# A change to a kernel

A Trainium2 kernel in Tile. Each change is traced through the code before it is run; then its result is given, and at the end why.

## The inputs

From the reference program:

~~~python
D_MODEL = 1024
BATCH = 1
SEQ = 512
DEPTH = 1
DEC_BATCH = 1
DEC_SEQ = 64
PAST_LEN = 1024
CHUNK = 64
D_MIX = D_MODEL
N_HEADS = 8
HEAD_DIM = 64
ATTN_DIM = N_HEADS * HEAD_DIM
IDX_HEADS = 8
IDX_DIM = 64
TOPK_MAX = 256
CONV_DIM = D_MIX - ATTN_DIM
CONV_WIDTH = 31
D_FF = 4 * D_MODEL
Q_BLOCK = CHUNK
EPS = 1e-6
NEG_INF = -1e30
PROJ_SIZES = (ATTN_DIM, ATTN_DIM, ATTN_DIM, IDX_HEADS * IDX_DIM, IDX_DIM, IDX_HEADS, CONV_DIM, CONV_DIM)
PROJ_DIM = int(sum(PROJ_SIZES))
PROJ_SPLITS = tuple(int(v) for v in np.cumsum(PROJ_SIZES)[:-1])
kernel_name = "hybrid_dsa_conformer_stream_step"
_drawn_inputs = setup_inputs
def setup_inputs(seed: int = 0) -> dict:
    key = jax.random.key(seed)
    ks = jax.random.split(key, 24)
    nrm = lambda k, shape, scale: jax.random.normal(k, shape, jnp.float32) * scale
    return {
        "x_prompt": nrm(ks[0], (BATCH, SEQ, D_MODEL), 1.0),
        "x_sample": nrm(ks[1], (DEC_BATCH, DEC_SEQ, D_MODEL), 1.0),
        "c_prompt": nrm(ks[2], (BATCH, D_MODEL), 1.0),
        "c_sample": nrm(ks[3], (DEC_BATCH, D_MODEL), 1.0),
        "cache_k": nrm(ks[4], (DEPTH, DEC_BATCH, PAST_LEN, N_HEADS, HEAD_DIM), 1.0),
        "cache_v": nrm(ks[5], (DEPTH, DEC_BATCH, PAST_LEN, N_HEADS, HEAD_DIM), 1.0),
        "cache_kidx": nrm(ks[6], (DEPTH, DEC_BATCH, PAST_LEN, IDX_DIM), 1.0),
        "state_conv": nrm(ks[7], (DEPTH, DEC_BATCH, CONV_WIDTH - 1, CONV_DIM), 0.5),
        "w_ada": nrm(ks[8], (DEPTH, D_MODEL, 6 * D_MODEL), 0.5 * D_MODEL ** -0.5),
        "b_ada": nrm(ks[9], (DEPTH, 6 * D_MODEL), 0.02),
        "norm1_g": 1.0 + nrm(ks[10], (DEPTH, D_MODEL), 0.02),
        "w_in": nrm(ks[11], (DEPTH, D_MODEL, PROJ_DIM), D_MODEL ** -0.5),
        "conv_w": nrm(ks[12], (DEPTH, CONV_WIDTH, CONV_DIM), CONV_WIDTH ** -0.5),
        "conv_b": nrm(ks[13], (DEPTH, CONV_DIM), 0.02),
        "conv_ln_g": 1.0 + nrm(ks[14], (DEPTH, CONV_DIM), 0.02),
        "conv_ln_b": nrm(ks[15], (DEPTH, CONV_DIM), 0.02),
        "w_out": nrm(ks[16], (DEPTH, D_MIX, D_MODEL), D_MIX ** -0.5),
        "norm2_g": 1.0 + nrm(ks[17], (DEPTH, D_MODEL), 0.02),
        "w_ff1": nrm(ks[18], (DEPTH, D_MODEL, D_FF), D_MODEL ** -0.5),
        "w_ff2": nrm(ks[19], (DEPTH, D_FF, D_MODEL), D_FF ** -0.5),
        "final_g": 1.0 + nrm(ks[20], (D_MODEL,), 0.02),
    }
def setup_inputs(seed=0):
    import zlib
    import numpy as np
    out = dict(_drawn_inputs(seed))
    spreads = {}
    factors = {'cache_k': 3.119,
     'norm1_g': 2.803,
     'conv_b': 8.0,
     'conv_ln_g': 26.945,
     'conv_ln_b': 25.196,
     'norm2_g': 6.245,
     'final_g': 8.379}
    for name, (base, spread) in spreads.items():
        noise = np.random.default_rng([zlib.crc32(name.encode()), seed]).standard_normal(out[name].shape)
        drawn = base * np.exp(spread * noise) if base else spread * noise
        out[name] = __import__('jax').numpy.asarray(drawn.astype(out[name].dtype))
    for name, factor in factors.items():
        out[name] = (out[name] * factor).astype(out[name].dtype)
    return out
~~~

## The kernel

This version passes the check below. Parts that the changes do not touch are left out, as marked.

~~~python
from contextlib import ExitStack
import concourse.bass as bass
import concourse.tile as tile
from concourse import mybir
from concourse._compat import with_exitstack
FT = mybir.dt.float32
FR = mybir.dt.float32r
BF = mybir.dt.bfloat16
I32 = mybir.dt.int32
AF = mybir.ActivationFunctionType
OP = mybir.AluOpType
AX = mybir.AxisListType
D = 1024
NK = 8
SEQ, SAMP = 512, 64
TOK = SEQ + SAMP
HALF = TOK // 2
JS = (slice(0, HALF), slice(HALF, TOK))
LS = (slice(0, 320), slice(320, TOK))
LT = ((0, 128), (128, 128), (256, 64), (320, 128), (448, 128))
SEGS = (((0, HALF, 0),), ((0, SEQ - HALF, 0), (SEQ - HALF, HALF, 1)))
PAST = 1024
KEYS = PAST + SAMP
KH = KEYS // 2
CH = ((0, 512), (512, 1024), (1024, KEYS))
NKEY = (128, 256, 384, 512)
TOPS = 256
FF = 4096
NP_ = 4
KP = FF // 128 // NP_
W = 31
ADA = 10
VEC, PEC = (0, 3), (1, 2)
P = dict(PRW=30, TPE=5, CS0=43, KYW=5, TAP=2, T0=20, IDX=2, TKS=12, ATT=4, SMP=6, MOD=21, CPW=15, MODL=6, S0=4, KEYW=5, TAPW=8, SCW=14, MODW=20, QIW=6, CSW=16, TKW=9, TK2=2, TKP=2, ATW=6, SMW=6, TT=3, CN1=8, CN2=21, CN3=8, RT=3, CNW=17)
HALO = W - 1
UW = HALO + SEQ + HALO + SAMP
CW = UW - HALO
CT = CW // 3
RW = CT + 28
EPS = 1e-6
NEG = -1e30
SENT = -3e38
FMAX = 3.4028234663852886e38
BIG = 1e33
SLOPES = [2.0 ** -(h + 1) for h in range(8)]
C_Q, C_K, C_V, C_QI, C_KI, C_GA, C_GB = 0, 512, 1024, 1536, 2048, 2120, 2632
WI_SCALE = 0.3535533845424652 * 0.125
SH1, SC1, G1, SH2, SC2, G2 = range(6)
R_B, R_G1, R_G2, R_CB, R_LG, R_LB, R_N = 0, 48, 56, 64, 68, 72, 76
A, B, S = slice(0, 64), slice(64, 128), slice(SEQ, TOK)
def f(ap):
    return ap.bitcast(FT)
def pump(g, n):
    for _ in range(n):
        next(g, None)
def chain(*gs):
    for g in gs:
        yield from g
@with_exitstack
def step_kernel(ctx: ExitStack, tc: tile.TileContext, io):
    nc = tc.nc
    act, dve, pool, pe = nc.scalar, nc.vector, nc.gpsimd, nc.tensor
    def new_pool(stack, name, bufs=1):
        return stack.enter_context(tc.tile_pool(name=name, bufs=bufs, reuse_waits="tile"))
    cst = new_pool(ctx, "cst")
    wgt = new_pool(ctx, "wgt", 2)
    med = new_pool(ctx, "med", 8)
    sml = new_pool(ctx, "sml", 8)
    big = new_pool(ctx, "big", 13)
    ps = ctx.enter_context(tc.tile_pool(name="ps", bufs=1, space=bass.MemoryType.PSUM))
    def mt(shape, dt, name, tag="m", bufs=2):
        return med.tile(shape, dt, name=name, tag=tag, bufs=bufs)
    def bank(tag, bufs):
        return ps.tile([128, 512], FT, name="ps_" + tag, tag=tag, bufs=bufs)
    def p_acc():
        return bank("acc", 3)
    def p_lg():
        return bank("lg", 2)
    def p_tp():
        return bank("tp", 2)
    def p_av():
        return bank("av", 1)
    def copy_to(eng, out, in_, scale=None):
        if eng is act:
            act.activation(out, in_, AF.Copy, scale=1.0 if scale is None else scale)
        elif eng is pool:
            pool.tensor_scalar(out, in_, 1.0, 1.0, op0=OP.mult, op1=OP.mult)
        elif scale is None:
            eng.tensor_copy(out, in_)
        else:
            eng.tensor_scalar(out, in_, scale, None, op0=OP.mult)
    def sub(eng, out, a, b):
        eng.tensor_tensor(out, a, b, op=OP.subtract)
    x_p, x_s = io["x_prompt"][0], io["x_sample"][0]
    w_ada, w_in, w_out = io["w_ada"][0], io["w_in"][0], io["w_out"][0]
    w_ff1, w_ff2 = io["w_ff1"][0], io["w_ff2"][0]
    def xtile(i):
        return (x_p[128 * i:128 * i + 128], 128) if i < 4 else (x_s, SAMP)
    start = ExitStack()
    stp = new_pool(start, "start")
    rows = stp.tile([128, 128], FT, name="rows")
    crow = stp.tile([16, 128], FT, name="crow")
    for s, ap in enumerate((io["c_prompt"], io["c_sample"])):
        nc.sync.dma_start(crow[8 * s:8 * s + 8, :], ap.rearrange("o (n c) -> (o n) c", c=128))
    parts = [(R_B, io["b_ada"]), (R_G1, io["norm1_g"]),
             (R_G2, io["norm2_g"]), (R_CB, io["conv_b"]), (R_LG, io["conv_ln_g"]), (R_LB, io["conv_ln_b"])]
    xt = []
    for i in range(5):
        src, n = xtile(i)
        t = stp.tile([128, D], FT, name=f"xtok{i}")
        nc.sync.dma_start(t[:n], src)
        xt.append((t, n))
        for r, ap in parts[2 * i:2 * i + 2]:
            k = ap.shape[1] // 128
            nc.sync.dma_start(rows[r:r + k, :], ap.rearrange("o (n c) -> (o n) c", c=128))
    BLOCKS = ((0, 2), (2, 2), (4, 2), (6, 1), (7, 1))
    def load_block(b):
        f0, nf = BLOCKS[b]
        tiles = []
        for v in range(2):
            for kh in range(2):
                t = stp.tile([128, 4, 256], FT, name="ada", tag="ada", bufs=ADA)[:, :, :128 * nf]
                c0 = 1024 * v + 128 * f0
                nc.sync.dma_start(t, w_ada[512 * kh:512 * kh + 512, c0:c0 + 128 * nf].rearrange("(k p) c -> p k c", p=128))
                tiles.append(t)
        return tiles
    wraw = {}
    def load_w(name, src, r0, c0, n=128):
        raw = wgt.tile([128, NK, 128], FT, name="wraw", tag="wraw", bufs=3)
        nc.sync.dma_start(raw[:, :, :n], src[r0:r0 + 1024, c0:c0 + n].rearrange("(k p) c -> p k c", p=128))
        wraw[name] = (raw, n)
    def split_w(name, hi=None, lo=None, eng=pool):
        raw, n = wraw.pop(name)
        if hi is None:
            hi = wgt.tile([128, NK, 128], FR, name="whi", tag="whi", bufs=2)
            lo = wgt.tile([128, NK, 128], FR, name="wlo", tag="wlo", bufs=2)
        copy_to(act, hi[:, :, :n], raw[:, :, :n])
        sub(eng, lo[:, :, :n], raw[:, :, :n], f(hi[:, :, :n]))
        return hi, lo, n
    small = stp.tile([128, 2, 512], FT, name="small")
    pool.memset(small[:, 0], 0.0)
    pool.memset(small[:64, 1], 0.0)
    ada = [load_block(0)]
    load_w("ki", w_in, 0, C_KI, 72)
    for s in range(4):
        n = 8 if s < 3 else 7
        nc.sync.dma_start(small[32 * s:32 * s + n, 0], io["conv_w"][0][s:s + 4 * n - 3:4])
    nc.sync.dma_start(small[:W, 1], io["conv_w"][0])
    nc.sync.dma_start(small[32:32 + HALO, 1], io["state_conv"][0, 0])
    load_w("gb0", w_in, 0, C_GB)
    ada.append(load_block(1))
    load_w("ga0", w_in, 0, C_GA)
    for b in (2, 3, 4):
        ada.append(load_block(b))
    begin = ExitStack()
    begin.enter_context(tc.manual_schedule(engines={mybir.EngineType.PE, mybir.EngineType.Activation, mybir.EngineType.DVE}))
    ident = cst.tile([128, 128], FT, name="ident")
    par = cst.tile([128, 128], FT, name="par")
    ones = cst.tile([128, 128], FT, name="ones")
    onec = cst.tile([128, 128], FT, name="onec")
    eps = cst.tile([128, 1], FT, name="eps")
    jp = stp.tile([128, 128], FT, name="jp")
    pool.iota(jp, pattern=[[1, 128]], base=0, channel_multiplier=-1, allow_small_or_imprecise_dtypes=True)
    dve.tensor_scalar(ident, jp, 0.0, None, op0=OP.is_equal)
    pa = mt([128, 128], FT, "pa")
    dve.tensor_scalar(pa, jp, 64.0, None, op0=OP.is_equal)
    dve.tensor_scalar(par, jp, -64.0, None, op0=OP.is_equal)
    dve.tensor_tensor(par, par, pa, op=OP.add)
    dve.tensor_tensor(par, par, ident, op=OP.add)
    pool.memset(ones, 1.0)
    pool.memset(onec, 1.0 / 512.0)
    pool.memset(eps, EPS)
    cs = cst.tile([128, NK, 32], FT, name="cs")
    pool.memset(cs, 0.0)
    cols = cst.tile([128, 128], FT, name="cols")
    def columns():
        t = p_tp()
        pe.transpose(t[:, :16], crow, ident[:16, :16])
        for s in range(2):
            act.activation(cs[:, :, s], t[:, 8 * s:8 * s + 8], AF.Silu)
        t = p_tp()
        pe.transpose(t[:, :R_N], rows[:R_N, :], ident[:R_N, :R_N])
        copy_to(dve, cols[:, :R_N], t[:, :R_N])
    mod = cst.tile([128, 6, 2, 8], FT, name="mod")
    sel = cst.tile([128, 2, 2], FT, name="sel")
    iv = ident.rearrange("p (v h x) -> p v h x", h=2, x=32)
    dve.tensor_tensor(sel, iv[:, :, 0, 0:2], iv[:, :, 1, 0:2], op=OP.add)
    def mod_steps(g, f0, nf, operand):
        w = 128 * nf
        t = p_tp()
        for kk in range(4):
            for v in range(2):
                for kh in range(2):
                    r = 32 * (2 * v + kh)
                    pe.matmul(t[r:r + 32, :w], lhsT=cs[:, 4 * kh + kk, :], rhs=operand(v, kh, kk),
                              start=kk == 0, stop=kk == 3, tile_position=(0, r))
        m = mt([128, 512], FT, "modrow", "mr", 1)
        copy_to(act, m[:, :w], t[:, :w])
        yield P["MODL"]
        t = p_tp()
        for c in range(nf):
            pe.matmul(t[:, 4 * c:4 * c + 4], lhsT=m[:, 128 * c:128 * c + 128], rhs=sel, start=True, stop=True)
        r = slice(f0, f0 + nf)
        src = t[:, :4 * nf].rearrange("p (c v s) -> p v s c", v=2, s=2)
        def both(c0):
            return cols[:, None, c0:c0 + nf].to_broadcast([128, 2, nf])
# ... lines 207 to 211 left out
    ssq = cst.tile([128, 8], FT, name="ssq")
    hat = stp.tile([128, NK, TOK], FT, name="hat")
    def rms(i):
        t, n = xt[i]
        junk = mt([128, D], BF, "junk")
        r = ssq[:n, i:i + 1]
        act.activation(junk[:n], t[:n], AF.Square, accum_out=r)
        act.activation(r, r, AF.Sqrt, bias=eps[:n], scale=1.0 / D)
        dve.reciprocal(r, r)
        dve.tensor_scalar(t[:n], t[:n], r, None, op0=OP.mult)
    def turn_in(i):
        t, n = xt[i]
        for b in range(2):
            p = p_lg() if b else p_acc()
            for c in range(4):
                k = 4 * b + c
                pe.transpose(p[:, n * c:n * c + n], t[:n, 128 * k:128 * k + 128], ident[:n, :n])
            copy_to(act if b else dve, hat[:, 4 * b:4 * b + 4, 128 * i:128 * i + n],
                    p[:, :4 * n].rearrange("p (k c) -> p k c", k=4))
    hT = []
    def modulate(k):
        h = big.tile([128, 2, TOK], FR, name="h", tag="b")
        full = mt([128, TOK], FT, "hfull")
        for s, r in ((0, slice(0, SEQ)), (1, S)):
            a, b = mod[:, SC1, s, k:k + 1], mod[:, SH1, s, k:k + 1]
            act.activation(h[:, 0, r], hat[:, k, r], AF.Identity, scale=a, bias=b)
            dve.tensor_scalar(full[:, r], hat[:, k, r], a, b, op0=OP.mult, op1=OP.add)
        sub(dve, h[:, 1, :], full, f(h[:, 0, :]))
        hT.append(h)
    def mm3(out, w, src, cs_, first, last):
        hi, lo = w
        pe.matmul(out, lhsT=hi, rhs=src[:, 0, cs_], start=first, stop=False)
        pe.matmul(out, lhsT=hi, rhs=src[:, 1, cs_], start=False, stop=False)
        pe.matmul(out, lhsT=lo, rhs=src[:, 0, cs_], start=False, stop=last)
    behind = [None]
    raws, ready, side, flags = [], [], [], set()
    def w_cols(c0):
        return w_in[:, c0:c0 + 128].rearrange("(k p) c -> p k c", p=128)
    def w_rows(hf, mm):
        return w_out[512 * hf:512 * hf + 512, 256 * mm:256 * mm + 256].rearrange("(k p) c -> p k c", p=128)
    def f_rows(src, r0, c0):
        return src[r0:r0 + 1024, c0:c0 + 128].rearrange("(k p) c -> p k c", p=128)
# ... lines 254 to 263 left out
    def fetch():
        if order:
            raw = wgt.tile([128, 1024], FT, name="wraw", tag="wraw", bufs=3)
            src = order.pop(0)
            nc.sync.dma_start(raw.rearrange("p (k c) -> p k c", k=src.shape[1]), src)
            raws.append(raw)
    def split():
        if raws:
            raw = raws.pop(0)
            hi, lo = stay.pop(0)() if len(stay) > len(raws) + len(order) else [
                wgt.tile([128, 1024], FR, name=nm, tag=nm, bufs=2) for nm in ("whi", "wlo")]
            for c in (slice(0, 512), slice(512, 1024)):
                copy_to(act, hi[:, c], raw[:, c])
                behind[0] = pool.tensor_tensor(lo[:, c], raw[:, c], f(hi[:, c]), op=OP.subtract).ins
            ready.append((hi, lo))
    def take():
        fetch()
        w = ready.pop(0)
        split()
        return w
    def spawn(g, wait=1):
        side.append([wait, g])
    def tick():
        for e in list(side):
            e[0] -= 1
            if e[0] <= 0:
                try:
                    e[0] = next(e[1]) or 1
                except StopIteration:
                    side.remove(e)
    def until(cond):
        while not cond():
            tick()
    def mtile(evac):
        hi, lo = take()
        for j in range(2):
            t = p_acc()
            for k in range(NK):
                c = slice(128 * k, 128 * k + 128)
                mm3(t[:, :HALF], (hi[:, c], lo[:, c]), hT[k], JS[j], k == 0, k == NK - 1)
                tick()
            evac(j, t[:, :HALF], JS[j])
    def evac_stack(dst, scale):
        def go(j, p, cs_):
            copy_to(act, dst[A, 0, cs_], p[A], scale)
            copy_to(act, dst[B, 1, cs_], p[B], scale)
            for o, s, hi in ((dst[B, 0, cs_], A, dst[A, 0, cs_]), (dst[A, 1, cs_], B, dst[B, 1, cs_])):
                if scale is None:
                    sub(dve, o, p[s], f(hi))
                else:
                    dve.scalar_tensor_tensor(o, p[s], scale, f(hi), op0=OP.mult, op1=OP.subtract)
        return go
    kiw = mt([128, TOK], FT, "kiw")
    kip = big.tile([128, 2, TOK], FR, name="kip", tag="b")
    def evac_ki(j, p, cs_):
        copy_to(dve, kiw[:72, cs_], p[:72])
        copy_to(act, kip[A, 0, cs_], p[A])
        copy_to(act, kip[B, 0, cs_], p[A])
        sub(dve, kip[A, 1, cs_], p[A], f(kip[A, 0, cs_]))
        sub(dve, kip[B, 1, cs_], p[A], f(kip[A, 0, cs_]))
    banks = []
    fw = {}
    def first_w(m, eng):
        hl = [stp.tile([128, NK, 128], FR, name=f"fw{m}{z}") for z in range(2)]
        fw[m] = split_w(("ki", "gb0", "ga0")[m], *hl, eng=eng)
    def front(b):
        f0, nf = BLOCKS[b]
        g = mod_steps(0, f0, nf, lambda v, kh, kk: ada[b][2 * v + kh][:, kk, :])
        next(g)
        yield
        pump(g, 1)
        for k in range(f0, f0 + nf):
            modulate(k)
            yield
    def products(k, *ms):
        h = hT[k]
        for i in ((0, 1), (2,)):
            for m in ms:
                hi, lo, n = fw[m]
                for j in range(2):
                    t = banks[2 * m + j][:n, :HALF]
                    for z in i:
                        w, x = ((hi, 0), (lo, 0), (hi, 1))[z]
                        pe.matmul(t, lhsT=w[:, k, :n], rhs=h[:, x, JS[j]], start=k + z == 0, stop=k == NK - 1 and z == 2)
    cw = cst.tile([128, 4, W], FT, name="cw")
    us = cst.tile([128, 4, 32], FT, name="us")
    wcol = cst.tile([128, 128], FT, name="wcol")
    i4 = cst.tile([128, 32], FT, name="i4")
    def conv_setup():
        t = p_tp()
        for c in range(4):
            pe.transpose(t[:, 64 * c:64 * c + 64], small[:64, 1, 128 * c:128 * c + 128], ident[:64, :64])
        tv = t[:, :256].rearrange("p (c j) -> p c j", c=4)
        t = p_lg()
        for b in range(16):
            for s in range(4):
                pe.matmul(t[32 * s:32 * s + 32, 8 * b:8 * b + 8], lhsT=small[:, 0, 32 * b:32 * b + 32],
                          rhs=ident[:, 32 * s:32 * s + 8], start=True, stop=True, tile_position=(0, 32 * s), skip_group_check=True)
        yield
        copy_to(act, cw, tv[:, :, :W])
        copy_to(act, us[:, :, :HALO], tv[:, :, 32:32 + HALO])
        copy_to(act, wcol, t[:, :128])
        dve.tensor_tensor(i4, ident[:, 0:32], ident[:, 32:64], op=OP.add)
        dve.tensor_tensor(i4, i4, ident[:, 64:96], op=OP.add)
        dve.tensor_tensor(i4, i4, ident[:, 96:128], op=OP.add)
    fr = [front(b) for b in range(5)]
    act.activation(ssq[:, 7:8], eps, AF.Sqrt)
    rms(0)
    rms(1)
    for i in range(5):
        if i < 3:
            rms(i + 2)
        if i == 3:
            columns()
        turn_in(i)
    def step(*todo):
        if not banks:
            banks.extend([p_acc(), p_acc(), p_acc(), p_lg(), p_lg(), p_av()])
        for e in todo:
            if isinstance(e, int):
                next(fr[e])
            else:
                products(*e)
    next(fr[0])
    first_w(0, pool)
    next(fr[0])
    setup = conv_setup()
    next(setup)
    first_w(1, pool)
    step((0, 0), 0)
    next(setup, None)
    step((1, 0), (0, 1))
    first_w(2, dve)
    step(1, (1, 1), 1, 1, (0, 2), (1, 2), (2, 0, 1, 2), (3, 0))
    step(2, (3, 1), 2, 3, 2, (3, 2), 3, (4, 0, 1, 2))
    fetch()
    fetch()
    ckr = big.tile([128, 8, 2, 64], FT, name="ckr", tag="b")
    for s in range(2):
        nc.sync.dma_start(ckr[:, :, s, :], io["cache_kidx"][0, 0].rearrange("(n p) d -> p n d", p=128))
    step(4, (5, 0), 4)
    split()
    step((5, 1), (5, 2), (6, 0), (7, 0))
    for j in range(2):
        evac_ki(j, banks[j][:, :HALF], JS[j])
    step((6, 1), (7, 1), (6, 2), (7, 2))
    begin.close()
    start.close()
    mid = ExitStack()
    mdp = new_pool(mid, "mid")
    drm = mid.enter_context(tc.tile_pool(name="drm", bufs=1, space=bass.MemoryType.DRAM))
    def dt_(shape, dt, name):
        return mdp.tile(shape, dt, name=name, tag="d", bufs=7)
    def conv_pe(c):
        wd = dt_([128, 32, 32], FT, "wd")
        pool.tensor_tensor(wd, i4[:, None, :].to_broadcast([128, 32, 32]),
                           wcol[:, 32 * c:32 * c + 32, None].to_broadcast([128, 32, 32]), op=OP.mult)
        ud = drm.tile([128, UW + 4], FT, name="ud", tag="ud", bufs=2)
        nc.sync.dma_start(ud, u[c])
        uv = ud.rearrange("(g p) x -> p g x", p=32)
        rps = []
        for h in range(3):
            rps.append(dt_([128, 4, RW], FT, "rep"))
            for s in range(4):
                nc.sync.dma_start(rps[h][32 * s:32 * s + 32], uv[:, :, CT * h + s:CT * h + s + RW])
        yield P["CPW"]
        for h in range(3):
            t = p_av()
            for g in range(8):
                for cg in range(4):
                    pe.matmul(t[32 * cg:32 * cg + 32, :CT], lhsT=wd[:, 8 * cg + g, :], rhs=rps[h][:, cg, 4 * g:4 * g + CT],
                              start=g == 0, stop=g == 7, tile_position=(0, 32 * cg), skip_group_check=True)
                yield
            act.activation(yc[c][:, CT * h:CT * h + CT], t[:, :CT], AF.Identity, bias=cols[:, R_CB + c:R_CB + c + 1])
# ... lines 438 to 440 left out
    yc = [mdp.tile([128, CW], FT, name=f"yc{c}") for c in range(4)]
    def glu_evac(c):
        u[c] = mdp.tile([128, UW + 4], FT, name="u", tag="u", bufs=4)
        with tc.issue_after(behind[0]):
            pool.memset(u[c][:, :HALO], 0.0)
            pool.memset(u[c][:, UW:], 0.0)
            copy_to(pool, u[c][:, HALO + SEQ:HALO + SEQ + HALO], us[:, c, :HALO])
        sig = mt([128, TOK], FT, "sig", "m", 2)
        def evac_gb(j, p, cs_):
            act.activation(sig[:, cs_], p, AF.Sigmoid)
        def evac_ga(j, p, cs_):
            for a, b, s in SEGS[j]:
                o = HALO + HALF * j + a + HALO * s
                dve.tensor_tensor(u[c][:, o:o + b - a], p[:, a:b], sig[:, HALF * j + a:HALF * j + b], op=OP.mult)
        return evac_gb, evac_ga
    def conv_state(c):
        t = p_tp()
        for s, o in enumerate((SEQ, SEQ + HALO + SAMP)):
            pe.transpose(t[:HALO, 128 * s:128 * s + 128], u[c][:, o:o + HALO], ident)
        m = mt([128, 2, 128], FT, "cso")
        copy_to(act, m[:HALO], t[:HALO, :256].rearrange("p (s x) -> p s x", s=2))
        for s, nm in enumerate(("conv_prompt", "conv_sample")):
            nc.sync.dma_start(io[nm][0, 0][:, 128 * c:128 * c + 128], m[:HALO, s])
        yield
    def glu(c):
        evac_gb, evac_ga = glu_evac(c)
        mtile(evac_gb)
        mtile(evac_ga)
        spawn(conv_state(c), P["CSW"])
        flags.add(("glu", c))
    def conv_taps(c):
        for j in range(W):
            src, w = u[c][:, j:j + CW], cw[:, c, j:j + 1]
            if j == 0:
                dve.tensor_scalar(yc[c], src, w, cols[:, R_CB + c:R_CB + c + 1], op0=OP.mult, op1=OP.add)
            else:
                dve.scalar_tensor_tensor(yc[c], src, w, yc[c], op0=OP.mult, op1=OP.add)
            yield
# ... lines 479 to 482 left out
    qi = [big.tile([128, 2, TOK], FR, name="qi", tag="b") for _ in range(4)]
    diag = mdp.tile([128, 12, 128], FR, name="diag")
    kiwt = mdp.tile([128, 5, 72], FT, name="kiwt")
    wsc = mdp.tile([128, 4, 8], FT, name="wsc")
    wss = mdp.tile([128, 4], FT, name="wss")
    kic = [dt_([128, 1024], FR, "kic") for _ in range(2)]
    score = [None] + [mdp.tile([128, 512], FT, name="score", tag="pT", bufs=4)[:, :NKEY[i]] for i in (1, 2, 3)]
    dm = [mdp.tile([128, NKEY[i]], FR, name=f"dm{i}") for i in range(4)]
    def keys():
        t = p_tp()
        for i in range(5):
            n = 128 if i < 4 else SAMP
            pe.transpose(t[:n, 72 * i:72 * i + 72], kiw[:72, 128 * i:128 * i + n], ident[:72, :72])
        copy_to(act, kiwt[:, :4, :], t[:, :288].rearrange("p (i c) -> p i c", c=72))
        copy_to(act, kiwt[:SAMP, 4, :], t[:SAMP, 288:360])
        nc.sync.dma_start(io["kidx_prompt"][0, 0].rearrange("(i p) d -> p i d", p=128), kiwt[:, :4, :64])
        nc.sync.dma_start(io["kidx_sample"][0, 0], kiwt[:SAMP, 4, :64])
        dve.tensor_scalar(wsc, kiwt[:, :4, 64:72], WI_SCALE, None, op0=OP.mult)
        wv = kiwt[:SAMP, 4, 64:72].rearrange("p (a s) -> p a s", s=2)
# ... lines 502 to 504 left out
        for b in range(2):
            t = p_tp()
            for c in range(4):
                pe.transpose(t[:, 128 * c:128 * c + 128], ckr[:, 4 * b + c].rearrange("p a d -> p (a d)"), ident)
            r = slice(512 * b, 512 * b + 512)
            copy_to(act, kic[0][:, r], t)
# ... lines 511 to 514 left out
    def bump():
        qdone[0] += 1
        yield
    def scores():
        qis = dt_([128, 4, 2, SAMP], FR, "qis")
        sacc = dt_([128, KEYS], FT, "sacc")
        sful.append(big.tile([128, KH], FT, name="sful", tag="b"))
        def prompt(h):
            for i in (1, 2, 3):
                n = NKEY[i]
                t = p_lg()
                lhs = qi[h // 2][:, h % 2, 128 * i:128 * i + 128]
                pe.matmul(t[:, :n], lhsT=lhs, rhs=kip[:, 0, :n], start=True, stop=False)
                pe.matmul(t[:, :n], lhsT=lhs, rhs=kip[:, 1, :n], start=False, stop=True)
                r = mt([128, 512], FT, "relu")
                act.activation(r[:, :n], t[:, :n], AF.Relu)
                if h == 0:
# ... lines 532 to 537 left out
        def sample(p):
            r = dt_([128, KEYS], FT, "srelu")
            lhs = qis[:, p].rearrange("p s t -> p (s t)")
            for c, (a, b) in enumerate(CH):
                t = p_lg() if c < 2 else p_tp()
                for q in range(2):
                    rhs = kip[:, q, S] if c == 2 else kic[q][:, a:b]
# ... lines 545 to 551 left out
        def total():
            for a, b, bank_ in ((0, 512, p_lg), (512, KH, p_tp)):
                t = bank_()
                for s in range(2):
                    pe.matmul(t[64 * s:64 * s + 64, :b - a], lhsT=par[:, :64], rhs=sacc[:, KH * s + a:KH * s + b], start=True,
                              stop=True, tile_position=(0, 64 * s), skip_group_check=True)
                copy_to(act, sful[0][:, a:b], t[:, :b - a])
                yield 2
            spawn(topk_sample(sful[0]), 1)
# ... lines 561 to 573 left out
    def distance(i):
        n = NKEY[i]
        d = mdp.tile([128, 512], FT, name="dist", tag="pr", bufs=2)[:, :n]
        with tc.issue_after(behind[0]):
            pool.iota(d, pattern=[[-1, n]], base=128 * i, channel_multiplier=1, allow_small_or_imprecise_dtypes=True)
        act.activation(d, d, AF.Abs)
        return d
    last = [None]
    def topk_prompt():
        def steps(*ts):
            m8 = [sml.tile([128, 8], FT, name="m8", tag="m8") for _ in ts]
            for m, i in zip(m8, ts):
                dve.max(m, score[i])
            for m, i in zip(m8, ts):
                last[0] = dve.match_replace(score[i], m, score[i], SENT).ins
        def penalty(i):
            n = NKEY[i]
            pen = mt([128, 512], FT, "pen")
            dve.tensor_scalar(pen[:, :n], score[i], SENT, BIG, op0=OP.not_equal, op1=OP.mult)
            last[0] = dve.tensor_tensor(dm[i], pen[:, :n], distance(i), op=OP.add).ins
            flags.add(("dm", i))
# ... lines 595 to 604 left out
    bits = mdp.tile([128, 16, 3], I32, name="bits")
    low = [29, 27, 25, 24] + list(range(22, -1, -2))
    dms = []
    def topk_sample(sful):
        sg = mdp.tile([128, 24], FT, name="sg")
# ... lines 610 to 613 left out
        dms.append(big.tile([128, KEYS], FR, name="dms", tag="b"))
        gc = mdp.tile([128, 2, KH], BF, name="gc", tag="sp", bufs=1)
        eq, cum = gc[:, 0], gc[:, 1].bitcast(mybir.dt.int16)
        def swap(dst, src):
            for o, i in ((A, B), (B, A)):
                dve.tensor_scalar(dst[o], src[i], -1.0, None, op0=OP.mult)
        def count(thr, op):
            dve.tensor_scalar(cum, sful, thr, 0.0, op0=op, op1=OP.add, accum_out=cnt)
            swap(oth, cnt)
            sub(dve, cnt, cnt, oth)
# ... lines 624 to 647 left out
        count(th, OP.is_gt)
        dve.tensor_scalar(eq, sful, th, None, op0=OP.is_equal)
        dve.tensor_scalar(cnt, cnt, -1.0, float(TOPS), op0=OP.mult, op1=OP.add)
        yield
# ... lines 652 to 657 left out
        for s, r in enumerate((A, B)):
            pool.iota(cum[r], pattern=[[-1, KH]], base=PAST - KH * s, channel_multiplier=1)
        dve.tensor_scalar(sful, eq, 0.0, BIG, op0=OP.is_equal, op1=OP.mult)
        act.activation(cum, cum, AF.Abs)
        dve.tensor_tensor(sful, sful, cum, op=OP.add)
# ... lines 663 to 668 left out
    qbd = mdp.tile([128, 4, 2, 128], FR, name="qbd")
    ksn = mdp.tile([128, 4, 2, SAMP], FR, name="ksn")
    vsn = mdp.tile([SAMP, 512], FT, name="vsn")
    st = {}
    def qkv(p):
# ... lines 674 to 676 left out
        def evac_q(j, t, cs_):
            n = HALF if j == 0 else SEQ - HALF
            r = slice(HALF * j, HALF * j + n)
            for s, (own, oth) in enumerate(((A, B), (B, A))):
                copy_to(act, qd[s][own, 0, r], t[own, :n], 0.125)
                copy_to(act, qd[s][oth, 0, r], t[own, :n], 0.125)
                dve.scalar_tensor_tensor(qd[s][own, 1, r], t[own, :n], 0.125, f(qd[s][own, 0, r]), op0=OP.mult, op1=OP.subtract)
                copy_to(act, qd[s][oth, 1, r], f(qd[s][own, 1, r]))
                if j:
                    o = qbd[own, p, :, 64 * s:64 * s + 64]
                    copy_to(act, o[:, 0], t[own, n:HALF], 0.125)
                    dve.scalar_tensor_tensor(o[:, 1], t[own, n:HALF], 0.125, f(o[:, 0]), op0=OP.mult, op1=OP.subtract)
        def evac_k(j, t, cs_):
            n = HALF if j == 0 else SEQ - HALF
            r = slice(HALF * j, HALF * j + n)
            copy_to(act, kst[A, 0, r], t[A, :n])
            copy_to(act, kst[B, 1, r], t[B, :n])
            sub(dve, kst[B, 0, r], t[A, :n], f(kst[A, 0, r]))
            sub(dve, kst[A, 1, r], t[B, :n], f(kst[B, 1, r]))
            if j:
                copy_to(act, ksn[:, p, 0], t[:, n:HALF])
                sub(dve, ksn[:, p, 1], t[:, n:HALF], f(ksn[:, p, 0]))
            copy_to(act, kv[:, 0, cs_], t)
        def evac_v(j, t, cs_):
            copy_to(act, kv[:, 1, cs_], t)
        def tokens(z):
            t = p_tp()
            for i in range(4):
                pe.transpose(t[:, 128 * i:128 * i + 128], kv[:, z, 128 * i:128 * i + 128], ident)
            m = mdp.tile([128, 4, 128], FT, name="kvtok", tag="kv", bufs=2) if z else mt([128, 4, 128], FT, "ktok")
            copy_to(act, m.rearrange("p i c -> p (i c)"), t)
            nm = ("k", "v")[z]
            nc.sync.dma_start(io[nm + "_prompt"][0, 0].rearrange("(i p) h d -> p i (h d)", p=128)[:, :, pc], m)
            if z:
                vtok.append(m)
            yield 2
            t = p_tp()
            pe.transpose(t[:SAMP, :128], kv[:, z, S], ident)
            o = vsn[:, pc] if z else mt([SAMP, 128], FT, "kvs")
            copy_to(act, o, t[:SAMP, :128])
            nc.sync.dma_start(io[nm + "_sample"][0, 0].rearrange("t h d -> t (h d)")[:, pc], o)
            if z == 0:
                st[p] = (qd, kst, vtok[0])
# ... lines 720 to 729 left out
    def attn_prompt(p):
# ... lines 731 to 734 left out
        mixT[p] = big.tile([128, 2, TOK], FR, name="mix", tag="b")
        units = [(i, s) for i in range(4) for s in range(2)]
        prob, probT = {}, {}
        def logits(x):
            i, s = units[x]
            n = NKEY[i]
            t = p_lg()
            for z in range(2):
                pe.matmul(t[:, :n], lhsT=qd[s][:, z, 128 * i:128 * i + 128], rhs=kst[:, s, :n], start=z == 0, stop=False)
            pe.matmul(t[:, :n], lhsT=diag[:, 2 * p + s, :], rhs=dm[i], start=False, stop=True)
            prob[x] = pt = mdp.tile([128, 512], FT, name="prob", tag="pr", bufs=2)
            m = sml.tile([128, 4], FT, name="mx", tag="mx")
            dve.tensor_reduce(m[:, 0:1], t[:, :n], axis=AX.X, op=OP.max, negate=True)
            act.activation(pt[:, :n], t[:, :n], AF.Exp, bias=m[:, 0:1], accum_out=m[:, 1:2])
            dve.reciprocal(m[:, 1:2], m[:, 1:2])
            pool.tensor_scalar(pt[:, :n], pt[:, :n], m[:, 1:2], 1.0, op0=OP.mult, op1=OP.mult)
        def turn(x):
            i, s = units[x]
            pt, t = prob.pop(x), p_tp()
            for c in range(i + 1):
                pe.transpose(t[:, 128 * c:128 * c + 128], pt[:, 128 * c:128 * c + 128], ident)
            probT[x] = mdp.tile([128, 512], FT, name="probT", tag="pT", bufs=4)
            copy_to(act, probT[x][:, :NKEY[i]], t[:, :NKEY[i]])
        def values(i):
            av = p_av()
            pts = [probT.pop(2 * i + s) for s in range(2)]
            for c in range(i + 1):
                for s in range(2):
                    pe.matmul(av[64 * s:64 * s + 64, :128], lhsT=vt[:, c, 64 * s:64 * s + 64],
                              rhs=pts[s][:, 128 * c:128 * c + 128], start=c == 0, stop=c == i, tile_position=(0, 64 * s),
                              skip_group_check=True)
            r = slice(128 * i, 128 * i + 128)
            copy_to(act, mixT[p][:, 0, r], av[:, :128])
            sub(dve, mixT[p][:, 1, r], av[:, :128], f(mixT[p][:, 0, r]))
# ... lines 769 to 779 left out
    def attn_sample(p):
        def load(nm, c):
            t = mdp.tile([128, 4, 128], FT, name="ct", tag="ct", bufs=2)
            src = io[nm][0, 0].rearrange("(i p) h d -> p i (h d)", p=128)
            nc.sync.dma_start(t, src[:, 4 * c:4 * c + 4, 128 * p:128 * p + 128])
            return t
        ck = [load("cache_k", c) for c in range(2)]
# ... lines 787 to 789 left out
        pt = mdp.tile([128, KEYS], FT, name="sprob", tag="sp", bufs=1)
        m = sml.tile([128, 8], FT, name="mx", tag="mx")
        kk = {2: ksn[:, p]}
        def kturn(c):
            t = p_tp()
            for i in range(4):
                pe.transpose(t[:, 128 * i:128 * i + 128], ck[c][:, i], ident)
            kk[c] = mdp.tile([128, 2, 512], FR, name="kT", tag="kT", bufs=1)
            copy_to(act, kk[c][:, 0], t)
            sub(dve, kk[c][:, 1], t, f(kk[c][:, 0]))
        def logits(c):
            a, b = CH[c]
            n = b - a
            t = p_lg()
            k = kk.pop(c)
            for x, (ql, kl) in enumerate(((0, 0), (0, 1), (1, 0))):
                pe.matmul(t[:, :n], lhsT=qbd[:, p, ql], rhs=k[:, kl], start=x == 0, stop=False)
            pe.matmul(t[:, :n], lhsT=diag[:, 8 + p, :], rhs=dms[0][:, a:b], start=False, stop=True)
            copy_to(act, pt[:, a:b], t[:, :n])
            dve.tensor_reduce(m[:, c:c + 1], t[:, :n], axis=AX.X, op=OP.max)
# ... lines 810 to 816 left out
        logits(2)
        dve.tensor_reduce(m[:, 3:4], m[:, :3], axis=AX.X, op=OP.max, negate=True)
        act.activation(pt, pt, AF.Exp, bias=m[:, 3:4], accum_out=m[:, 4:5])
        dve.reciprocal(m[:, 4:5], m[:, 4:5])
# ... lines 821 to 823 left out
        for b, (a, e) in enumerate(CH):
            t = p_tp()
            n = min(128, e - a)
            w = (e - a) // n
            for c in range(w):
                pe.transpose(t[:n, 128 * c:128 * c + 128], pt[:, a + n * c:a + n * c + n], ident)
            pT = mdp.tile([128, 512], FT, name="sprobT", tag="pT", bufs=4)
            copy_to(act if b else dve, pT[:n, :128 * w], t[:n, :128 * w])
# ... lines 832 to 834 left out
        for b, (pT, n, w) in enumerate(pTs):
            for c in range(w):
                for s in range(2):
                    lhs = cv[b][:, c, 64 * s:64 * s + 64] if b < 2 else vsn[:, 128 * p + 64 * s:128 * p + 64 * s + 64]
                    pe.matmul(av[64 * s:64 * s + 64, :64], lhsT=lhs, rhs=pT[:n, 128 * c + 64 * s:128 * c + 64 * s + 64],
                              start=b + c == 0, stop=b == 2, tile_position=(0, 64 * s), skip_group_check=True)
        copy_to(act, mixT[p][:, 0, S], av[:, :64])
        sub(dve, mixT[p][:, 1, S], av[:, :64], f(mixT[p][:, 0, S]))
        flags.add(("sample", p))
        yield
    def mod_rest():
        def load(g, fb):
            tl = []
            for v in range(2):
                t = mdp.tile([128, NK, 128], FT, name="ada2", tag="ada2", bufs=2)
                c0 = 2048 * g + 1024 * v + 128 * fb
                nc.sync.dma_start(t, w_ada[:, c0:c0 + 128].rearrange("(k p) c -> p k c", p=128))
                tl.append(t)
            return tl
# ... lines 854 to 862 left out
    def spread(acc, scale, dst, dg):
        t = p_tp()
        pe.matmul(t[:, 0:5], lhsT=ones, rhs=ones[:, 0:5], start=True, stop=True)
        for i in range(5):
            n = 128 if i < 4 else SAMP
            pe.matmul(t[:n, i:i + 1], lhsT=acc[:, 128 * i:128 * i + n], rhs=ones[:, 0:1], start=True, stop=True)
        r = sml.tile([128, 8], FT, name="rs", tag="rs", bufs=2)[:, :5]
        act.activation(r, t[:, :5], AF.Sqrt, bias=eps, scale=scale)
        dve.reciprocal(r, r)
        dgv = dg.rearrange("p (i c) -> p i c", i=5)
        dve.tensor_tensor(dgv, ident[:, None, :].to_broadcast([128, 5, 128]), r[:, :, None].to_broadcast([128, 5, 128]), op=OP.mult)
        yield P["CN3"]
        ta, tb = p_tp(), p_tp()
        pe.matmul(ta, lhsT=ones, rhs=dg[:, :SEQ], start=True, stop=True)
        pe.matmul(tb[:, :SAMP], lhsT=ones, rhs=dg[:, SEQ:TOK], start=True, stop=True)
        copy_to(act, dst[:, :SEQ], ta)
        copy_to(act, dst[:, S], tb[:, :SAMP])
        yield
    mixC = []
    def conv_norm():
        while "taps" not in flags:
            yield
        sm = mdp.tile([128, UW + 4], FT, name="csum", tag="u", bufs=4)
# ... lines 886 to 889 left out
        YR = ((0, SEQ, 0), (SEQ, TOK, SEQ + HALO))
        mean = [p_lg(), p_lg()]
        for (a, b, o), t in zip(YR, mean):
            pe.matmul(t[:, :b - a], lhsT=onec, rhs=sm[:, o:o + b - a], start=True, stop=True)
        s2 = mdp.tile([128, UW + 4], FT, name="csq", tag="u", bufs=4)
        for c in range(4):
# ... lines 896 to 908 left out
    def mix_conv():
        for c in range(4):
            m = big.tile([128, 2, TOK], FR, name="mixc", tag="b")
            copy_to(act, m[:, 0], yc[c][:, :TOK])
            sub(dve, m[:, 1], yc[c][:, :TOK], f(m[:, 0]))
            mixC.append(m)
    x1 = []
    def residual_in():
        for _ in range(4):
            x1.append(big.tile([128, 2, TOK], FT, name="x1", tag="b"))
        todo = [(b, i) for b in range(2) for i in range(5)]
        xs = []
        def load():
            if todo:
                b, i = todo.pop(0)
                src, n = xtile(i)
                t = dt_([128, 512], FT, "xre")
                nc.sync.dma_start(t[:n], src[:, 512 * b:512 * b + 512])
                xs.append((t, n))
        load()
        load()
        for b in range(2):
            for i in range(5):
                t, n = xs.pop(0)
                q = p_tp()
                for c in range(4):
                    pe.transpose(q[:, n * c:n * c + n], t[:n, 128 * c:128 * c + 128], ident[:n, :n])
                for kk in range(2):
                    copy_to(act if kk else dve, x1[2 * b + kk][:, :, 128 * i:128 * i + n],
# ... lines 938 to 941 left out
    def residual(t, r, m, g):
        xm = x1[m // 2][:, m % 2]
        for s, a, b in ((0, r.start, min(r.stop, SEQ)), (1, max(r.start, SEQ), r.stop)):
            if a < b:
                dve.scalar_tensor_tensor(xm[:, a:b], t[:, a - r.start:b - r.start], mod[:, g, s, m:m + 1], xm[:, a:b],
                                         op0=OP.mult, op1=OP.add)
# ... lines 948 to 965 left out
    def prepare():
# ... lines 967 to 974 left out
        for h in range(8):
            pool.tensor_scalar(diag[:, h, :], ident, -SLOPES[h], 1.0, op0=OP.mult, op1=OP.mult)
        yield 4
        for p in range(4):
            for s in range(2):
                r = slice(64 * s, 64 * s + 64)
                pool.tensor_scalar(diag[r, 8 + p, :], ident[r], -SLOPES[2 * p + s], 1.0, op0=OP.mult, op1=OP.mult)
        yield
    def samples():
        for p in range(4):
            yield from attn_sample(p)
    def convs_pe():
        for c in PEC:
            while "scores" not in flags or ("glu", c) not in flags:
                yield
            yield 8
            yield from conv_pe(c)
    def convs():
        taps = [conv_taps(c) for c in range(4)]
        yield P["S0"]
        for _ in range(P["T0"]):
# ... lines 996 to 1004 left out
        flags.add("taps")
    with tc.manual_schedule(engines={mybir.EngineType.PE}):
        spawn(prepare(), P["PRW"])
        spawn(keys(), P["KEYW"])
# ... lines 1009 to 1030 left out
    mid.close()
    late = ctx.enter_context(ExitStack())
    ffp = new_pool(late, "ff")
    def ft_(shape, dt, name):
        return ffp.tile(shape, dt, name=name, tag="d", bufs=21)
    mlp = ExitStack()
    mlp.enter_context(tc.manual_schedule(engines={mybir.EngineType.PE, mybir.EngineType.Activation, mybir.EngineType.DVE,
                                                  mybir.EngineType.Pool}))
    act.activation(ssq[:, 7:8], eps, AF.Sqrt)
    s2 = ft_([128, TOK], FT, "s2x")
    h2 = [ft_([128, 2, TOK + 2], FR, "h2") for _ in range(NK)]
# ... lines 1042 to 1046 left out
    def settle():
        while owed:
            owed.pop(0)()
    def norm2(m, j):
        xm, h, r = x1[m // 2][:, m % 2], h2[m], JS[j]
        settle()
        q = p_tp()[:, :HALF]
        segs = [(slice(HALF * j + o, HALF * j + e), mod[:, SC2, s, m:m + 1]) for o, e, s in SEGS[j]]
        for c, a in segs:
            act.activation(h[:, 0, c], xm[:, c], AF.Copy, scale=a)
        act.activation(q, xm[:, r], AF.Square)
        def rest():
            for c, a in segs:
                dve.scalar_tensor_tensor(h[:, 1, c], xm[:, c], a, f(h[:, 0, c]), op0=OP.mult, op1=OP.subtract)
            if m == 0:
                copy_to(dve, s2[:, r], q)
            else:
                dve.tensor_tensor(s2[:, r], q, s2[:, r], op=OP.add)
# ... lines 1065 to 1070 left out
    def p_ff():
        turns[0] += 1
        return (p_av, p_lg, p_lg, p_acc, p_acc, p_acc)[turns[0] % 6]()
    def weight():
        return [w.rearrange("p (k c) -> p k c", k=NK) for w in take()]
    def group(t, w, src, r, ks):
        for k in ks:
            mm3(t, (w[0][:, k], w[1][:, k]), src[k], r, k == 0, k == NK - 1)
    FRONT, LAST = range(NK - 1), range(NK - 1, NK)
    JX = (slice(0, HALF), slice(HALF, TOK + 2))
    def ff1(ts, parts=(range(NK),)):
        w = weight()
        for ks in parts:
            for j in (1, 0):
                if j not in ts:
                    ts[j] = p_ff()[:, :HALF + 2 * j]
                group(ts[j], w, h2, JX[j], ks)
            yield
    def ff1_evac(ts):
        a = ft_([128, 2, TOK], FR, "a")
        z = mt([128, TOK], FT, "z")
        bs = sml.tile([128, 2], FT, name="bs", tag="bs")
        copy_to(dve, bs, ts[1][:, HALF:HALF + 2])
        def half(j):
            r, q = JS[j], ts[j][:, :HALF]
            dve.tensor_tensor(z[:, r], q, rbc[:, r], op=OP.mult)
            settle()
            for o, e, s in SEGS[j]:
                y = z[:, HALF * j + o:HALF * j + e]
                act.activation(y, y, AF.Relu, bias=bs[:, s:s + 1])
            act.activation(q, z[:, r], AF.Square)
            def rest():
                copy_to(dve, a[:, 0, r], q)
                sub(dve, a[:, 1, r], q, f(a[:, 0, r]))
            owed.append(rest)
# ... lines 1106 to 1126 left out
    def second_layer(ws, ms, a_, rs):
        gs = [(m, r, p_ff()[:, :r.stop - r.start]) for m in ms for r in rs]
        for m, r, t in gs:
            group(t, ws[m], a_, r, FRONT)
        for m, r, t in gs:
            group(t, ws[m], a_, r, LAST)
            residual(t, r, m, G2)
# ... lines 1134 to 1144 left out
    def kept(m):
        if m < 4:
            return [big.tile([128, 1024], FR, name="wl", tag="b") for _ in range(2)]
        return [ft_([128, 1024], FR, "wl") for _ in range(2)]
    stay += [lambda m=m: kept(m) for m in range(NK)]
    a_ = first_layer(NP_ - 1)
    fg = ft_([128, D], FT, "fg")
    g = io["final_g"]
    nc.sync.dma_start(fg, bass.AP(tensor=g.tensor, offset=g.offset, ap=[[0, 128], [1, D]]))
    fs = cst.tile([128, 5, 8], FT, name="fs")
    def final(i, o, n, ks, y, p):
        t = p()
        w = 128 * len(ks)
        for c, k in enumerate(ks):
            pe.transpose(t[:n, 128 * c:128 * c + 128], x1[k // 2][:, k % 2, o:o + n], ident)
        r = slice(128 * ks[0], 128 * ks[0] + w)
        dve.tensor_tensor(y[:n, r], t[:n, :w], fg[:n, r], op=OP.mult)
        junk = mt([128, 512], FT, "junk2")
        act.activation(junk[:n, :w], t[:n, :w], AF.Square, accum_out=fs[:n, i, ks[0] // 2:ks[0] // 2 + 1])
# ... lines 1164 to 1186 left out
    ys = [big.tile([128, D], FT, name="y", tag="b") for _ in range(2)]
# ... lines 1188 to 1203 left out
_INS = ["x_prompt", "x_sample", "c_prompt", "c_sample", "cache_k", "cache_v", "cache_kidx", "state_conv", "w_ada",
        "b_ada", "norm1_g", "w_in", "conv_w", "conv_b", "conv_ln_g", "conv_ln_b", "w_out", "norm2_g", "w_ff1",
        "w_ff2", "final_g"]
_OUTS = [("y_prompt", (1, 512, 1024)), ("y_sample", (1, 64, 1024)), ("k_prompt", (1, 1, 512, 8, 64)),
# ... lines 1208 to 1210 left out
def kernel(**inputs):
# ... lines 1212 to 1215 left out
    arrays, io = {}, {}
    for name in _INS:
# ... lines 1218 to 1221 left out
        io[name] = nc.dram_tensor(name, a.shape, mybir.dt.from_np(a.dtype), kind="ExternalInput").ap()
    for name, shape in _OUTS:
        io[name] = nc.dram_tensor(name, shape, FT, kind="ExternalOutput").ap()
# ... lines 1225 to 1229 left out
~~~

## The check

Each version is built for the chip and then run in the instruction-level simulator with its race detector on. The run must end, and the outputs must be finite and agree with the reference within bounds. A version can fail by a data race, a semaphore race, a deadlock, NaN or inf, wrong values, a read of memory that it has not written, or a refusal by the build. The simulator fills memory that was never written with NaN and refuses most reads of bytes that still belong to an earlier tile. Tile gives a tile its slot at its first write; tiles of one tag take their slots in the order in which the code first writes them, while other ready work may be reordered; a deadlock over slots is found when the kernel is built.

## Change 1, to the kernel above

~~~diff
--- before.py
+++ after.py
@@ -29,7 +29,7 @@
 NP_ = 4
 KP = FF // 128 // NP_
 W = 31
-ADA = 10
+ADA = 15
 VEC, PEC = (0, 3), (1, 2)
 P = dict(PRW=30, TPE=5, CS0=43, KYW=5, TAP=2, T0=20, IDX=2, TKS=12, ATT=4, SMP=6, MOD=21, CPW=15, MODL=6, S0=4, KEYW=5, TAPW=8, SCW=14, MODW=20, QIW=6, CSW=16, TKW=9, TK2=2, TKP=2, ATW=6, SMW=6, TT=3, CN1=8, CN2=21, CN3=8, RT=3, CNW=17)
 HALO = W - 1
@@ -98,6 +98,25 @@
         return (x_p[128 * i:128 * i + 128], 128) if i < 4 else (x_s, SAMP)
     start = ExitStack()
     stp = new_pool(start, "start")
+    begin = ExitStack()
+    begin.enter_context(tc.manual_schedule(engines={mybir.EngineType.PE, mybir.EngineType.Activation, mybir.EngineType.DVE,
+                                                     mybir.EngineType.Pool}))
+    ident = cst.tile([128, 128], FT, name="ident")
+    par = cst.tile([128, 128], FT, name="par")
+    ones = cst.tile([128, 128], FT, name="ones")
+    onec = cst.tile([128, 128], FT, name="onec")
+    eps = cst.tile([128, 1], FT, name="eps")
+    jp = stp.tile([128, 128], FT, name="jp")
+    pool.iota(jp, pattern=[[1, 128]], base=0, channel_multiplier=-1, allow_small_or_imprecise_dtypes=True)
+    dve.tensor_scalar(ident, jp, 0.0, None, op0=OP.is_equal)
+    pa = mt([128, 128], FT, "pa")
+    dve.tensor_scalar(pa, jp, 64.0, None, op0=OP.is_equal)
+    dve.tensor_scalar(par, jp, -64.0, None, op0=OP.is_equal)
+    dve.tensor_tensor(par, par, pa, op=OP.add)
+    dve.tensor_tensor(par, par, ident, op=OP.add)
+    pool.memset(ones, 1.0)
+    pool.memset(onec, 1.0 / 512.0)
+    pool.memset(eps, EPS)
     rows = stp.tile([128, 128], FT, name="rows")
     crow = stp.tile([16, 128], FT, name="crow")
     for s, ap in enumerate((io["c_prompt"], io["c_sample"])):
@@ -107,12 +126,12 @@
     xt = []
     for i in range(5):
         src, n = xtile(i)
-        t = stp.tile([128, D], FT, name=f"xtok{i}")
+        t = stp.tile([128, D], FT, name=f"xtok{i}", tag="ada", bufs=ADA)
         nc.sync.dma_start(t[:n], src)
         xt.append((t, n))
         for r, ap in parts[2 * i:2 * i + 2]:
             k = ap.shape[1] // 128
-            nc.sync.dma_start(rows[r:r + k, :], ap.rearrange("o (n c) -> (o n) c", c=128))
+            pool.dma_start(rows[r:r + k, :], ap.rearrange("o (n c) -> (o n) c", c=128))
     BLOCKS = ((0, 2), (2, 2), (4, 2), (6, 1), (7, 1))
     def load_block(b):
         f0, nf = BLOCKS[b]
@@ -138,40 +157,22 @@
         sub(eng, lo[:, :, :n], raw[:, :, :n], f(hi[:, :, :n]))
         return hi, lo, n
     small = stp.tile([128, 2, 512], FT, name="small")
-    pool.memset(small[:, 0], 0.0)
-    pool.memset(small[:64, 1], 0.0)
     ada = [load_block(0)]
     load_w("ki", w_in, 0, C_KI, 72)
-    for s in range(4):
-        n = 8 if s < 3 else 7
-        nc.sync.dma_start(small[32 * s:32 * s + n, 0], io["conv_w"][0][s:s + 4 * n - 3:4])
-    nc.sync.dma_start(small[:W, 1], io["conv_w"][0])
-    nc.sync.dma_start(small[32:32 + HALO, 1], io["state_conv"][0, 0])
     load_w("gb0", w_in, 0, C_GB)
     ada.append(load_block(1))
     load_w("ga0", w_in, 0, C_GA)
     for b in (2, 3, 4):
         ada.append(load_block(b))
-    begin = ExitStack()
-    begin.enter_context(tc.manual_schedule(engines={mybir.EngineType.PE, mybir.EngineType.Activation, mybir.EngineType.DVE}))
-    ident = cst.tile([128, 128], FT, name="ident")
-    par = cst.tile([128, 128], FT, name="par")
-    ones = cst.tile([128, 128], FT, name="ones")
-    onec = cst.tile([128, 128], FT, name="onec")
-    eps = cst.tile([128, 1], FT, name="eps")
-    jp = stp.tile([128, 128], FT, name="jp")
-    pool.iota(jp, pattern=[[1, 128]], base=0, channel_multiplier=-1, allow_small_or_imprecise_dtypes=True)
-    dve.tensor_scalar(ident, jp, 0.0, None, op0=OP.is_equal)
-    pa = mt([128, 128], FT, "pa")
-    dve.tensor_scalar(pa, jp, 64.0, None, op0=OP.is_equal)
-    dve.tensor_scalar(par, jp, -64.0, None, op0=OP.is_equal)
-    dve.tensor_tensor(par, par, pa, op=OP.add)
-    dve.tensor_tensor(par, par, ident, op=OP.add)
-    pool.memset(ones, 1.0)
-    pool.memset(onec, 1.0 / 512.0)
-    pool.memset(eps, EPS)
     cs = cst.tile([128, NK, 32], FT, name="cs")
     pool.memset(cs, 0.0)
+    pool.memset(small[:, 0], 0.0)
+    pool.memset(small[:64, 1], 0.0)
+    for s in range(4):
+        n = 8 if s < 3 else 7
+        pool.dma_start(small[32 * s:32 * s + n, 0], io["conv_w"][0][s:s + 4 * n - 3:4])
+    pool.dma_start(small[:W, 1], io["conv_w"][0])
+    pool.dma_start(small[32:32 + HALO, 1], io["state_conv"][0, 0])
     cols = cst.tile([128, 128], FT, name="cols")
     def columns():
         t = p_tp()
@@ -354,7 +355,7 @@
         for c in range(4):
             pe.transpose(t[:, 64 * c:64 * c + 64], small[:64, 1, 128 * c:128 * c + 128], ident[:64, :64])
         tv = t[:, :256].rearrange("p (c j) -> p c j", c=4)
-        t = p_lg()
+        t = p_tp()
         for b in range(16):
             for s in range(4):
                 pe.matmul(t[32 * s:32 * s + 32, 8 * b:8 * b + 8], lhsT=small[:, 0, 32 * b:32 * b + 32],
@@ -384,26 +385,30 @@
                 next(fr[e])
             else:
                 products(*e)
+    def warm(n):
+        t = p_tp()
+        for _ in range(n):
+            pe.matmul(t[:, :128], lhsT=ones, rhs=ones, start=True, stop=True)
+    first_w(0, dve)
     next(fr[0])
-    first_w(0, pool)
+    warm(3)
     next(fr[0])
+    warm(6)
+    first_w(1, dve)
+    step((0, 0), 0)
+    first_w(2, dve)
+    step((0, 1, 2), 1, (1, 0), 1, 1, (1, 1, 2), (2, 0, 1, 2), 2, (3, 0), 2, 2, (3, 1, 2), (4, 0), 3, (4, 1), 3, (4, 2))
     setup = conv_setup()
     next(setup)
-    first_w(1, pool)
-    step((0, 0), 0)
+    step((5, 0), 4)
     next(setup, None)
-    step((1, 0), (0, 1))
-    first_w(2, dve)
-    step(1, (1, 1), 1, 1, (0, 2), (1, 2), (2, 0, 1, 2), (3, 0))
-    step(2, (3, 1), 2, 3, 2, (3, 2), 3, (4, 0, 1, 2))
     fetch()
     fetch()
     ckr = big.tile([128, 8, 2, 64], FT, name="ckr", tag="b")
     for s in range(2):
         nc.sync.dma_start(ckr[:, :, s, :], io["cache_kidx"][0, 0].rearrange("(n p) d -> p n d", p=128))
-    step(4, (5, 0), 4)
+    step((5, 1, 2), 4, (6, 0), (7, 0))
     split()
-    step((5, 1), (5, 2), (6, 0), (7, 0))
     for j in range(2):
         evac_ki(j, banks[j][:, :HALF], JS[j])
     step((6, 1), (7, 1), (6, 2), (7, 2))
~~~

### Trace

1. The diff, hunk by hunk.
 - `ADA = 10` becomes 15: slots of tag `ada` in pool `start`.
 - `begin`, its manual scope (now with Pool) and `ident`, `par`, `ones`, `onec`, `eps`, `jp` move ahead of the loads.
 - `xtok{i}` takes tag `ada`; the `rows` loads move from `nc.sync` to `pool`.
 - The memsets and loads of `small` move after `cs`; the loads go to the Pool queue.
 - `conv_setup` takes its second bank from `p_tp()` instead of `p_lg()`.
 - `warm(n)` is added on tag `tp`. `first_w` subtracts on `dve`. The order of fronts, products and `setup` changes.

2. Space of tag `ada`. `xtok` is [128, 1024] fp32, 4096 bytes per partition, and an `ada` tile is 4·256·4 = 4096 bytes. Before: 5·4096 + 10·4096 = 61440. After: 15·4096 = 61440. No growth.

3. Can the `ada` slots lock up? The order of first writes is xtok 0 to 4, then blocks 0 to 4 with four tiles each, 25 in all. Fifteen fit: five xtok, blocks 0 and 1, and two tiles of block 2. Tiles 15 to 19 need xtok 0 to 4, which are last read by the transposes in `turn_in(0..4)`. Those wait on `rms` and `ident`, and neither needs a later block. Tiles 20 to 23 need block 0, last read by the `mod_steps` matmuls at the first `next(fr[0])`. Tile 24, the last of block 4, needs block 1's first tile, read at fr[1]'s first part, well before fr[4]. The sync loads between them use three `wraw` slots, and there are three `load_w` calls. This place closes.

4. Are the moved writes to `small` ahead of the readers? `pool.memset(small[:, 0], 0.0)` and `pool.memset(small[:64, 1], 0.0)` precede the loads in code, and the loads precede `conv_setup`. Tile records the memset-to-DMA write overlap and the DMA-to-PE read, and generates the waits. Rows 64 and up of `small[:, 1]` stay unwritten, but the transpose reads `small[:64, 1]` only. The `rows` loads are plain fp32 copies, legal from GpSimd. `pe.transpose` reads `rows[:R_N]`: 48+8+8+4+4+4 = 76 rows, all six parts loaded.

5. `warm` reads `ones`, written by `pool.memset(ones, 1.0)`. The output is 128 fp32 columns in one bank, each matmul a whole group with start and stop. Nothing reads the bank, so its slot is released after the PE's own writes. At `warm(3)`, fr[0]'s `tp` tile is freed by the Activation copy into `m`, which already stands earlier in the code. No circle arises.

6. `first_w(m, dve)`: `copy_to(act, hi, raw)` then `sub(dve, lo, raw, f(hi))`, all SBUF operands. These replace Pool's subtraction and depend only on `raw`. Legal, with writers ahead of readers.

7. How often is each front advanced? A front with nf = 2 yields three times, with nf = 1 twice. fr[0]: two bare `next` plus one in `step`, 3. fr[1]: 3. fr[2]: 3. fr[3]: 2. fr[4]: one in `step((5, 0), 4)`, one in `step((5, 1, 2), 4, ...)`, 2. No StopIteration. `hT` at (4, 0): k = 0 to 5 exist; at (5, 0) likewise; k = 6 comes from fr[3]'s second advance and k = 7 from fr[4]'s second, before (6, 0) and (7, 0). The products of every m = 0, 1, 2 over k = 0 to 7 each occur once. The starts at k + z == 0 precede the rest, and z = 2 at k = 7 comes last.

8. PSUM banks at the moved `conv_setup`. Tags: acc 3, lg 2, tp 2, av 1, eight in all. `banks` takes `p_acc` three times, `p_lg` twice and `p_av` once, and holds them until the projection results are read. By `next(setup)` the products through k = 4 have written all six. Only the two `tp` slots are free for anything else.

9. The first half of `conv_setup`: `t = p_tp()` receives four transposes and `tv` is a view of it. Then the new `t = p_tp()` receives 64 matmuls. Then `yield`. The readers of these tiles, `copy_to(act, cw, tv[:, :, :W])`, `copy_to(act, us[:, :, :HALO], ...)` and `copy_to(act, wcol, t[:, :128])`, come only after the yield. The earlier tp users, in fr[3]'s two parts, have their evacuations already in the code, so setup's two tiles do obtain slots 0 and 1. After `next(setup)` both are live: 2 of 2.

10. Does anything take a third `tp` tile before `next(setup, None)`? The line between is `step((5, 0), 4)`. `products(5, 0)` writes banks[0] and banks[1] only. The element 4 runs `next(fr[4])`, its first advance by step 7, which runs `next(g)` in `front`: `mod_steps(0, 7, 1, ...)` begins `t = p_tp()` and issues `pe.matmul(t[r:r + 32, :w], ...)`, w = 128, 16 matmuls. It then issues `copy_to(act, m[:, :w], t[:, :w])` and yields. That is a third `tp` tile at its first write.

11. Who could free a slot? The third tile needs setup's first tile, whose last readers are the `cw` and `us` copies on Activation. Those were issued by `next(setup, None)`, after the `m` copy of fr[4]. The region lies inside `manual_schedule(engines={PE, Activation, DVE, Pool})`, so Activation keeps code order, and the Trainium skill's PSUM page adds that ScalarE's queue is strict FIFO. The circle is:
 - PE: fr[4]'s first matmul waits for the release of `tv`'s bank.
 - Activation: the `m` copy waits for that matmul.
 - Activation: the `cw`, `us` and `wcol` copies, which give the release, stand behind the `m` copy.

12. Could the circle be open elsewhere? The second setup tile is no escape: its only reader, the `wcol` copy, is also behind the `m` copy. Lines 207 to 211 fall after `mod_steps`' first yield and cannot alter this first part. In the old order the second setup tile was an `lg` bank, and between the halves stood only `products(0, 0)` on acc banks and fr[0]'s third advance, `modulate(1)`, which takes no PSUM. So the old text held one tp slot there with nothing asking for another. The circle is new.

13. Remaining places. The later `fetch()` takes a fourth `wraw` slot, free after `first_w(0, dve)`. `split()` puts `pool.tensor_tensor` on the now manual Pool after its own Activation copy. No second fault shows.

14. Weighing: the `ada` sharing was the widest alteration and it closes by step 3. The tp circle depends on no timing: three live tiles on two slots, with the releases behind the waiter in a fixed Activation order. The forecast is a deadlock over slots, found when the kernel is built.

Verdict before the run: it deadlocks (chance of passing: 4 in 100).

### Result

The version deadlocked.

~~~text
DeadlockException: Deadlock detected!
Tile wraw_868 (needed by I-869, InstDMACopy from kernel.py::269) is waiting for a slot of tag 'wraw' (without tag= or offset=, a tile's tag is its name) of pool 'wgt' (bufs=3); all of that tag's slots are held by wraw_644, wraw_646, wraw_771.
Tile ps_tp_619 (needed by I-620, InstMatmult from kernel.py::196) is waiting for a slot of tag 'tp' of pool 'ps' (bufs=2); all of that tag's slots are held by ps_tp_543, ps_tp_548.
If the tiles on a line above must be live at the same time, raise bufs= for their tag or give some of them another tag.
  line 1230, in kernel: with tile.TileContext(nc) as tc:
~~~

## Trying a fix

Step 11 found it: ps_tp_619, fr[4]'s bank, waits at I-620 for ps_tp_543 or ps_tp_548, the two tiles of conv_setup. The other line follows from it: wraw_868, a fetch() tile, waits for split()'s Activation copies behind the stuck m copy.

~~~diff
--- before.py
+++ after.py
@@ -401,6 +401,7 @@
     setup = conv_setup()
     next(setup)
-    step((5, 0), 4)
+    step((5, 0))
     next(setup, None)
+    step(4)
     fetch()
     fetch()
~~~

The copies to cw, us and wcol now precede fr[4]'s matmuls and its m copy, so two tp tiles are the most live at once. products(5, 0) still separates setup's halves and takes no new bank. fr[4] is still advanced twice, and its mr tile follows fr[3]'s last reader. The wraw wait goes with the circle. What remains is a fault the build had not reached, in the widened manual scope or the shared ada slots; none shows. Chance of passing: 88 in 100.

The patched version passed the check.

The run confirms that the deadlock is gone and that the build had no second fault behind it; the patched version was not run on a chip. The patch cures the fault. It only puts fr[4]'s first part behind `conv_setup`'s second half in the code, and keeps the rest of the change. The shared `ada` slots and the widened manual scope passed together with it, and neither was tested alone.

## Why change 1 failed

The deciding rule comes from the code and the message: a tag has its fixed count of slots. Once all are held, the reader of the next tile must not stand, on an engine held in code order, ahead of copies without which no slot is freed. Before the change, the second setup tile was on `lg`, and between the halves stood `first_w(1, pool)`, `products(0, 0)` and `modulate(1)`, none of which takes a `tp` tile.

On a chip. The build stops while the instructions are being ordered, so no program exists and nothing reaches a chip.

The trace in hindsight. The forecast was right, with the right cause. Steps 9 to 11 decided it.

Step 13 is false in "takes a fourth `wraw` slot": the tag has bufs=3, so the fetch writes a fourth tile into one of three slots. Its statement that no second fault shows holds, since the `wraw` line of the message went away in the patched version, in which no `wraw` line was touched.

The pass also bears out steps 3 and 4 on the shared `ada` slots and the moved `small` and `rows` loads, as far as build and simulator go. Step 12 says that between the old halves stood only `products(0, 0)` and `modulate(1)`. That is false: `first_w(1, pool)` stood there too, though it takes no PSUM. Step 6 is false in saying of the `first_w` calls without exception that they replace Pool's subtraction, since `first_w(2, dve)` was already on `dve`. None of these slips touches the forecast.

To carry over. When a generator's halves are moved apart or its tile changes tag, count the live tiles of that tag across the yield, including those of generators advanced in between. Where they outnumber the slots, check that the copies needed to free a slot do not stand behind the waiting tile's own reader on an engine held in code order.
